# A change to a kernel

A Trainium2 kernel in raw Bass. Each change is traced through the code before it is run; then its result is given, and at the end why.

## The inputs

From the reference program:

~~~python
D_MODEL = 1024
BATCH = 1
SEQ = 512
DEPTH = 1
DEC_BATCH = 8
DEC_SEQ = 4
PAST_LEN = 4096
PAGE_SIZE = 128
N_HEADS_M = 4
HEAD_DIM_M = 256
D_MLSTM = N_HEADS_M * HEAD_DIM_M
MLSTM_CHUNK = 64
POOL_WINDOWS = (2, 4, 8, 16)
N_POOL_GROUPS = 4
POOL_GROUP_DIM = 128
D_POOL = N_POOL_GROUPS * POOL_GROUP_DIM
POOL_BUF = 15
N_EXPERTS = 16
N_EXPERT_GROUPS = 4
EXPERTS_PER_GROUP = N_EXPERTS // N_EXPERT_GROUPS
TOP_K = 2
D_EXPERT = 512
N_IN = 4 * D_MLSTM + 2 * N_HEADS_M + D_POOL + 2 * D_MODEL
ALPHA = (2 * DEPTH) ** 0.25
BETA = (8 * DEPTH) ** -0.25
LN_EPS = 1e-5
kernel_name = "xlstm_pool_moe_hybrid_step"
_drawn_inputs = setup_inputs
def setup_inputs(seed: int = 0) -> dict:
    key = jax.random.key(seed)
    ks = jax.random.split(key, 24)
    nrm = jax.random.normal
    H, dh = N_HEADS_M, HEAD_DIM_M
    forget_bias = jnp.linspace(3.0, 6.0, H)[None, :] + 0.1 * nrm(ks[7], (DEPTH, H))
    input_bias = 0.1 * nrm(ks[8], (DEPTH, H))
    return {
        "x_prompt": nrm(ks[0], (BATCH, SEQ, D_MODEL), jnp.float32),
        "x_sample": nrm(ks[1], (DEC_BATCH, DEC_SEQ, D_MODEL), jnp.float32),
        "state_C": nrm(ks[2], (DEPTH, DEC_BATCH, H, dh, dh), jnp.float32) * dh ** -0.5,
        "state_n": 0.5 * nrm(ks[3], (DEPTH, DEC_BATCH, H, dh), jnp.float32),
        "state_m": 0.5 * nrm(ks[4], (DEPTH, DEC_BATCH, H), jnp.float32),
        "state_pool": nrm(ks[5], (DEPTH, DEC_BATCH, POOL_BUF, D_POOL), jnp.float32),
        "w_in": nrm(ks[6], (DEPTH, D_MODEL, N_IN), jnp.float32) * D_MODEL ** -0.5,
        "b_gate": jnp.concatenate([input_bias, forget_bias], axis=-1).astype(jnp.float32),
        "hn_gain": 1.0 + 0.02 * nrm(ks[9], (DEPTH, H, dh), jnp.float32),
        "w_pool": nrm(ks[10], (DEPTH, N_POOL_GROUPS, POOL_GROUP_DIM, POOL_GROUP_DIM), jnp.float32) * POOL_GROUP_DIM ** -0.5,
        "pool_scale": 1.0 + 0.1 * nrm(ks[11], (DEPTH, D_POOL), jnp.float32),
        "w_proj_a": nrm(ks[12], (DEPTH, D_MLSTM, D_MODEL), jnp.float32) * D_MLSTM ** -0.5,
        "w_proj_b": nrm(ks[13], (DEPTH, D_POOL, D_MODEL), jnp.float32) * D_POOL ** -0.5,
        "w_out": nrm(ks[14], (DEPTH, D_MODEL, D_MODEL), jnp.float32) * (BETA * D_MODEL ** -0.5),
        "ln1_g": 1.0 + 0.02 * nrm(ks[15], (DEPTH, D_MODEL), jnp.float32),
        "ln1_b": 0.02 * nrm(ks[16], (DEPTH, D_MODEL), jnp.float32),
        "ln2_g": 1.0 + 0.02 * nrm(ks[17], (DEPTH, D_MODEL), jnp.float32),
        "ln2_b": 0.02 * nrm(ks[18], (DEPTH, D_MODEL), jnp.float32),
        "w_router": nrm(ks[19], (D_MODEL, N_EXPERTS), jnp.float32) * D_MODEL ** -0.5,
        "b_router": 0.01 * nrm(ks[20], (N_EXPERTS,), jnp.float32),
        "w_e_gate": nrm(ks[21], (DEPTH, N_EXPERTS, D_MODEL, D_EXPERT), jnp.float32) * D_MODEL ** -0.5,
        "w_e_up": nrm(ks[22], (DEPTH, N_EXPERTS, D_MODEL, D_EXPERT), jnp.float32) * D_MODEL ** -0.5,
        "w_e_down": nrm(ks[23], (DEPTH, N_EXPERTS, D_EXPERT, D_MODEL), jnp.float32) * (BETA * D_EXPERT ** -0.5),
    }
def setup_inputs(seed=0):
    import zlib
    import numpy as np
    out = dict(_drawn_inputs(seed))
    spreads = {}
    factors = {}
    for name, (base, spread) in spreads.items():
        noise = np.random.default_rng([zlib.crc32(name.encode()), seed]).standard_normal(out[name].shape)
        drawn = base * np.exp(spread * noise) if base else spread * noise
        out[name] = __import__('jax').numpy.asarray(drawn.astype(out[name].dtype))
    for name, factor in factors.items():
        out[name] = (out[name] * factor).astype(out[name].dtype)
    return out
~~~

## The kernel

This version passes the check below. Parts that the changes do not touch are left out, as marked.

~~~python
from contextlib import ExitStack
import concourse.bass as bass
from concourse import mybir
ALU = mybir.AluOpType
ACT = mybir.ActivationFunctionType
F32 = mybir.dt.float32
F32R = mybir.dt.float32r
BF16 = mybir.dt.bfloat16
I32 = mybir.dt.int32
U32 = mybir.dt.uint32
AX = mybir.AxisListType
P = 128
DM = 1024
SEQ, DB, DT = 512, 8, 4
NS = DB * DT
N = SEQ + NS
PT = SEQ // P
NT = PT + 1
HALF = N // 2
H, DH = 4, 256
NG, GD, BUF = 4, 128, 15
NE, EG, DE = 16, 4, 512
KT = DM // P
VW = DH + 2
ALPHA = 2.0 ** 0.25
# ... lines 26 to 29 left out
ROWS = [P] * PT + [NS]
# ... lines 31 to 43 left out
def _wide_order():
# ... lines 45 to 59 left out
    order += [("XT", NT - 1)]
    return {unit: i for i, unit in enumerate(order)}
Z = _wide_order()
J_WO = Z["WO", 0]
T_COL, T_SIL, T_N, T_HEAD, T_POOL, T_PREV, T_POUT, T_NOUT, T_LOGIT, T_POS = (
# ... lines 65 to 71 stand in the diff
        self.sem, self.base, self.count, self.per, self.turn = sem, 0, 0, 0, 0
    def value(self):
        return self.turn * self.per + (self.base + self.count) if self.per else self.base + self.count
    def mark(self, ins):
        ins.then_inc(self.sem, 1)
# ... lines 77 to 80 left out
    def end(self, turns):
        assert self.count == self.per, (self.count, self.per)
        self.base, self.count, self.per, self.turn = self.base + self.per * turns, 0, 0, 0
def build(nc, consts, x_prompt, x_sample, state_C, state_n, state_m, state_pool, w_in, b_gate, hn_gain, w_pool,
          pool_scale, w_proj_a, w_proj_b, w_out, ln1_g, ln1_b, ln2_g, ln2_b, w_router, b_router, w_e_gate, w_e_up,
          w_e_down, y_prompt, y_sample, C_prompt, n_prompt, m_prompt, pool_prompt, C_sample, n_sample, m_sample,
          pool_sample):
    ctx = ExitStack()
    sems = {}
    def sem(name):
# ... lines 91 to 96 stand in the diff
    cursor = [at0]
    WIDTH = {F32: 4, F32R: 4, BF16: 2, I32: 4, U32: 4}
    def place(name, shape, dt, offset):
        return nc.alloc_sbuf_tensor_at(name, shape, dt, offset=offset)
# ... lines 101 to 105 left out
    def keep(name, shape, dt=F32):
        t = place(name, shape, dt, cursor[0])
        cursor[0] += size(shape, dt)
        return t
# ... lines 110 to 113 left out
    def lay(start, end, *items):
        out = []
        for name, shape, dt in items:
            out.append(place(name, shape, dt, start))
            start += size(shape, dt)
        assert start <= end, (items[-1][0], start - end)
        return out
# ... lines 121 to 130 left out
    seq4 = keep("seq4", [P, 2])
    rep4 = keep("rep4", [H, 3, P])
    wm = keep("wm", [P, H, 2])
    gain = keep("gain", [P, KT])
    pscale = keep("pscale", [P, NG])
# ... lines 136 to 143 stand in the diff
    den = keep("den", [P, 2, NT])
    hst = keep("hst", [P, NT, 6])
    hmv = keep("hmv", [P, NT, 2])
    hve = keep("hve", [P, NT])
    hrs = keep("hrs", [P, NT])
# ... lines 149 to 159 left out
    XW = KT * N + 96
    r_xt = region(2 * XW * 4)
    r_ht = region(KT * N * 4)
    r1 = region(73088)
    end = cursor[0]
    assert end <= limit, (end - limit)
    r_moe = r1 + 31744
    XT_END, HT_END = r_xt + 2 * XW * 4, r1
    x_hi, x_lo = lay(r_xt, XT_END, ("x_hi", [P, XW], F32R), ("x_lo", [P, XW], F32R))
    (ht,) = lay(r_ht, HT_END, ("ht", [P, KT, N], F32))
    (xn,) = lay(r1, end, ("xn", [P, NT, DM], F32))
    li, lf, bcum, g_r, m_r, mt, nm, em = lay(r_ht, HT_END, *[(f"row_{n}", [H, N], F32) for n in
                                             ("li", "lf", "b", "g", "m", "mt", "nm", "em")])
    w_r = lf
# ... lines 174 to 182 stand in the diff
    r_sg = r1 + 13568 + size([P, NT, VW])
    sg0, sg1, sg2, sg3, wp, spn = lay(
        r_sg, r_moe, ("sg0", [P, N], F32), ("sg1", [P, N], F32), ("sg2", [P, N], F32), ("sg3", [P, N], F32),
        ("wp", [P, NG, GD], F32), ("spn", [DB * BUF, NG * GD], F32))
    sga, sgb = lay(r_moe, end, ("sga", [P, N], F32), ("sgb", [P, N], F32))
# ... lines 188 to 201 left out
    x1, lng, lnb = lay(r_xt, XT_END, ("x1", [P, NT, DM], F32), ("lng", [P, DM], F32), ("lnb", [P, DM], F32))
# ... lines 203 to 211 left out
    rsm, rk, before_b, ones_b, gates_ab, dest_f, dx, cnt_v, ovf, incl, obase, zero16, idx_f, ovx, tok_bf, dest_i, idx_i, idx_c, ctl = lay(
# ... lines 213 to 218 left out
    xg0, xg1, xgh0, xgh1, xgl0, xgl1, gs, hs, ys0, ys1, oh2 = lay(
        r_moe, end, ("xg0", [P, DM], F32), ("xg1", [P, DM], F32), ("xgh0", [P, KT, P], F32R),
        ("xgh1", [P, KT, P], F32R), ("xgl0", [P, KT, P], F32R), ("xgl1", [P, KT, P], F32R), ("gs", [P, DE], F32),
        ("hs", [P, DE], F32), ("ys0", [P, DM], F32), ("ys1", [P, DM], F32), ("oh2", [P, 2, NT, P], BF16))
    lg, pr, tmp_r, sel, gate, pos = lay(
# ... lines 224 to 229 stand in the diff
    def expert_slot(n):
        s = n % EXPERT_SLOTS
        return (split_hi[:, s, :], split_lo[:, s, :]) if s < SPLIT_SLOTS else (last_hi[:], last_lo[:])
    ya_rows = place("ya_rows", [P, PT, DM], F32, at_hi)
# ... lines 234 to 237 left out
    psum = ctx.enter_context(nc.psum_tensor("psum", [P, 8, 512], F32))
# ... lines 239 to 244 left out
    def narrow(j):
        return psum[:, 4 + j % 2, :]
    def halves(j):
        return wide(j)[:, :, 0:HALF]
    id_in, cst_in, par_in, gate_in, wg_in, nn_in, spn_in, wp_in, x1in, ln_in, wr_in = (
        sem(n) for n in (
            "id_in", "cst_in", "par_in", "gate_in", "wg_in", "nn_in", "spn_in", "wp_in", "x1in", "ln_in", "wr_in"))
# ... lines 252 to 257 stand in the diff
    z_done, t_done, h_done = sem("z_done"), sem("t_done"), sem("h_done")
    z_free = [sem("z_free0"), sem("z_free1")]
    t_free = [sem("t_free0"), sem("t_free1")]
    h_free = [sem(f"h_free{i}") for i in range(4)]
    x_done, x_lo_ok = sem("x_done"), sem("x_lo_ok")
    x_hi_ok, wgh_ok, wgl_ok, wgz_ok = (sem(n) for n in ("x_hi_ok", "wgh_ok", "wgl_ok", "wgz_ok"))
    dve, act, pool = sem("dve_step"), sem("act_step"), sem("pool_step")
# ... lines 265 to 273 stand in the diff
                         "gl_ok", ))
    mt2_ok, mix_ok, mxh_ok, mxl_ok = (
        sem(n) for n in ("mt2_ok", "mix_ok", "mxh_ok", "mxl_ok"))
    lv_ok, lr_ok, x1_out, x1_ok = (sem(n) for n in ("lv_ok", "lr_ok", "x1_out", "x1_ok"))
    sh_ok, se_ok, sel_ok, slot_ok, oh_ok, ix_done, idx_ok, xa_ok, bf_ok = (
        sem(n) for n in ("sh_ok", "se_ok", "sel_ok", "slot_ok", "oh_ok", "ix_done", "idx_ok", "xa_ok", "bf_ok"))
    xt_done, xgh_ok, xgl_ok, w_used, sig_ok, hs_ok, hi_done, hth_ok, htl_ok, ya_ok, yd_ok, y_out = (
        sem(n) for n in ("xt_done", "xgh_ok", "xgl_ok", "w_used", "sig_ok", "hs_ok", "hi_done", "hth_ok",
                         "htl_ok", "ya_ok", "yd_ok", "y_out"))
    g_in = [sem("g_in0"), sem("g_in1")]
    ys_out = [sem("ys_out0"), sem("ys_out1")]
    oh2_ok, ix2_done, ix2_ok, held_ok = (sem(n) for n in ("oh2_ok", "ix2_done", "ix2_ok", "held_ok"))
    y15_out, last_out = sem("y15_out"), sem("last_out")
    ya_in = [sem(f"ya_in{i}") for i in range(NT)]
    yb_in = [sem(f"yb_in{i}") for i in range(NT)]
    xal_ok, dve_tail = sem("xal_ok"), sem("dve_tail")
    dg_ok, xa2_ok, pc_ok, pf_ok = (sem(n) for n in ("dg_ok", "xa2_ok", "pc_ok", "pf_ok"))
    v2_ok, r2_ok, n2_ok, bias_out = (sem(n) for n in ("v2_ok", "r2_ok", "n2_ok", "bias_out"))
# ... lines 292 to 294 left out
    def z_evacuated(eng, j):
        eng.wait_ge(z_free[j % 2], j // 2 + 1)
    def t_room(eng, j):
        if j >= 2:
            eng.wait_ge(t_free[j % 2], j // 2)
# ... lines 300 to 311 stand in the diff
    def h_evac(eng, h, n):
        eng.wait_ge(state_free(n), states_before(h, n) + 1)
# ... lines 314 to 330 left out
    def dense_split_hi(eng, c):
        eng.wait_ge(raw_in[c % RAW_SLOTS], 16 * (c // RAW_SLOTS + 1))
        if c >= SPLIT_SLOTS:
            eng.wait_ge(z_done, chunk_end(c - SPLIT_SLOTS) + 1)
        nc.scalar.copy(split_hi[:, c % SPLIT_SLOTS, :], raw[:, c % RAW_SLOTS, :]).then_inc(w_hi, 1)
# ... lines 336 to 356 left out
    whole = lambda c: slice(c * P, (c + 1) * P)
# ... lines 358 to 360 left out
    def _(sp):
        def load_chunk(c, src, k=KT):
# ... lines 363 to 365 left out
            dst = raw[:, s, :].rearrange("p (k n) -> p k n", k=k)
            sp.dma_start(dst, src).then_inc(raw_in[s], 16)
        def win(col_, n=256):
            return w_in[0][:, col_:col_ + n].rearrange("(k p) n -> p k n", p=P)
        def load_state(h):
# ... lines 371 to 379 stand in the diff
                sp.dma_start(C_sample[0][:, h, dt * P:(dt + 1) * P, :].rearrange("b p e -> p b e"),
                             cb[:, :, dt, 0:DH]).then_inc(c_out, 16)
# ... lines 382 to 393 left out
        def dense_chunk(c):
            if c < C_O:
                src = win((c % 3) * DM + (c // 3) * DH)
            elif c < C_U:
                src = win(3 * DM + 256 * (c - C_O))
            elif c < C_O3:
                src = win(u0 + 256 * (c - C_U))
            else:
                src = (win(3 * DM + 768), win(g0), win(g0 + DM))[c - C_O3]
# ... lines 403 to 405 left out
        for h in range(H):
            dense_chunk(3 * h + 8)
            if h == 0:
                with nc.allow_non_contiguous_dma(reason="one number for each head and sequence"):
# ... lines 410 to 416 stand in the diff
                store_sample_state(h)
# ... lines 418 to 424 left out
        sp.wait_ge(t_done, T_HEAD + 4 * T_PER_HEAD - 1)
# ... lines 426 to 429 left out
        w_a = w_proj_a[0].rearrange("(k p) n -> p k n", p=P)
# ... lines 431 to 439 stand in the diff
        load_chunk(C_PB + 1, w_b[:, :, 512:1024], k=4)
# ... lines 441 to 449 left out
        sp.wait_ge(z_done, J_WO)
        sp.wait_ge(y_out, 32)
        sp.wait_ge(y15_out, 16)
        for i in range(PT):
            sp.dma_start(x1[:, i, :], x_prompt[0, i * P:(i + 1) * P, :]).then_inc(x1in, 16)
        sp.dma_start(x1[0:NS, PT, :], x_sample.rearrange("b t d -> (b t) d")).then_inc(x1in, 16)
        sp.dma_start(lng[:], ln1_g[0].partition_broadcast(P)).then_inc(ln_in, 16)
        sp.dma_start(lnb[:], ln1_b[0].partition_broadcast(P)).then_inc(ln_in, 16)
        def expert_chunk(slot, n_wait, wt, e, half):
            if n_wait is not None:
                sp.wait_ge(w_lo, n_wait)
            if wt is w_e_down:
                dst = raw2[:, slot, :].rearrange("p (k n) -> p k n", k=2)
                src = wt[0][bass.ds(e, 1)].rearrange("o (p k) n -> p (o k) n", p=P)[:, 2 * half:2 * half + 2, :]
            else:
                dst = raw2[:, slot, :].rearrange("p (k n) -> p k n", k=4)
                src = wt[0][bass.ds(e, 1)].rearrange("o (p k) n -> p (o k) n", p=P)[:, 4 * half:4 * half + 4, :]
            sp.dma_start(dst, src).then_inc(raw2_in[slot], 16)
# ... lines 468 to 471 left out
        for n in range(2):
# ... lines 473 to 484 stand in the diff
                                            (w_e_gate, 0), (w_e_gate, 1))):
# ... lines 486 to 507 left out
        sp.wait_ge(n_out, 64)
# ... lines 509 to 512 left out
    def _(pl):
# ... lines 514 to 516 left out
        with nc.allow_non_contiguous_dma(reason="eight gate columns and small parameters"):
# ... lines 518 to 528 left out
        for b in range(0, XTRA, 4):
            pl.dma_start(y_slots[(NE + b) * P:(NE + b + 4) * P, :].rearrange("(b p) d -> p b d", p=P),
                         x_hi[:, 0:4 * DM].bitcast(F32).rearrange("p (b d) -> p b d", b=4)).then_inc(y_out, 16)
        pl.dma_start(y_slots[(NE - 1) * P:NE * P, :], x_hi[:, 0:DM].bitcast(F32)).then_inc(y15_out, 16)
        for h in range(H):
            pl.wait_ge(var_ok, h + 1)
            nc.gpsimd.tensor_tensor(hrs[:], hve[:], minus_half, ALU.pow).then_inc(rstd_ok, 1)
# ... lines 536 to 554 left out
            pl.dma_start(y_slots[e * P:(e + 1) * P, :], ys[e % 2][:]).then_inc(ys_out[e % 2], 16)
# ... lines 556 to 561 stand in the diff
        pl.wait_ge(y_out, 32)
# ... lines 563 to 600 left out
        for i in range(NT):
# ... lines 602 to 606 left out
            dst = y_prompt[0, i * P:(i + 1) * P, :] if i < PT else y_sample.rearrange("b t d -> (b t) d")
            pl.dma_start(dst, x1[0:r, i, :], accum_op=ALU.add).then_inc(outs, 16)
    @block.scalar
    def _(ac):
# ... lines 611 to 613 left out
        for i in range(NT):
            r = ROWS[i]
            ac.wait_ge(x_done, i + 1)
            src = startup(i).rearrange("p b (q t) -> p (b q) t", q=4)[:, :, 0:r]
# ... lines 618 to 660 left out
        for q, row in enumerate((g_r, em, w_r)):
# ... lines 662 to 669 left out
        for h in range(H):
            j = Z["B", h]
            ac.wait_ge(z_done, j + 1)
            nc.scalar.copy(two(bm[:, h, :]), halves(j)).then_inc(z_free[j % 2], 1)
        dense_split_hi(ac, 5)
        def decay(h):
            ac.wait_ge(diag_ok, h + 1)
# ... lines 677 to 683 left out
            nc.scalar.activation(ps_[:], ps_[:], ACT.Exp).then_inc(e_ok, 1)
        def heads_out(h):
            for c in range(2):
                j = Z["S", h, c]
                ac.wait_ge(z_done, j + 1)
                dst, scale = ht[:, 2 * h + c, :], ch[h % 2][:, 15 + c:16 + c]
                nc.scalar.activation(dst[:, 0:SEQ], wide(j)[:, 0, :], ACT.Copy, scale=scale)
# ... lines 691 to 702 stand in the diff
            if ct >= 2:
                ac.wait_ge(gl_ok, ct - 1)
            nc.scalar.activation(two(s[:]), halves(j), ACT.Sigmoid).then_inc(z_free[j % 2], 1)
        def gate_high(ct):
            ac.wait_ge(hg_ok, ct + 1)
            nc.scalar.copy(gh[:, ct, :], o_gate[ct][:]).then_inc(gh_ok, 1)
        for h in range(H - 1):
            decay(h)
            ac.wait_ge(t_done, T_HEAD + T_PER_HEAD * h + 7)
            ac.wait_ge(qm_ok, h + 1)
# ... lines 713 to 719 stand in the diff
            sample_values(h + 1)
# ... lines 721 to 726 left out
        ac.wait_ge(t_done, T_HEAD + T_PER_HEAD * h + 7)
        ac.wait_ge(qm_ok, h + 1)
        gate_sig(1)
# ... lines 730 to 736 stand in the diff
        gate_high(3)
# ... lines 738 to 743 stand in the diff
        ac.wait_ge(gl_ok, 6)
        for g in range(NG):
            j = Z["U", g]
            ac.wait_ge(z_done, j + 1)
# ... lines 748 to 761 left out
        def mix_sig(t, q):
            j = Z["M", t, q]
            ac.wait_ge(z_done, j + 1)
# ... lines 765 to 806 left out
        def expert_hi(n, used_sem, used, in_more=0, slot=None):
# ... lines 808 to 810 left out
            nc.scalar.copy(hi, raw2[:, n % MOE_SLOTS, :]).then_inc(w_hi, 1)
        def evac_x1t(i):
            r, j = ROWS[i], Z["XT", i]
            ac.wait_ge(z_done, j + 1)
            src = wide(j).rearrange("p b (q t) -> p (b q) t", q=4)[:, :, 0:r]
            nc.scalar.copy(x1t[i % 2][:, :, 0:r], src).then_inc(z_free[j % 2], 1)
# ... lines 817 to 824 left out
        expert_hi(2, z_done, Z["T", NT - 1] + 1)
# ... lines 826 to 834 stand in the diff
            nc.scalar.copy(hth[:], psum[:, 6, :].rearrange("p (q t) -> p q t", q=4)).then_inc(hth_ok, 1)
        def gate_sigmoid():
            nc.scalar.activation(gs[:], psum[:, 2, :], ACT.Sigmoid).then_inc(sig_ok, 1)
        def store_half(e):
# ... lines 839 to 844 stand in the diff
        ac.wait_ge(xt_done, 2)
# ... lines 846 to 851 left out
        def turn(e, odd, last=False, y_used=None):
# ... lines 853 to 863 left out
                    expert_hi(n0 - 2 + j, w_used, 6 * e + (j - 1), more)
# ... lines 865 to 870 stand in the diff
        turn(1, True)
        turn(2, False)
        with ac.Fori(1, NE // 2 - 1) as t:
            turn(2 * t + 1, True, y_used=(ys_out[0], 16 * t))
# ... lines 875 to 905 left out
    def _(ve_):
# ... lines 907 to 917 left out
        for i in range(NT):
            r = ROWS[i]
            ve_.wait_ge(x_hi_ok, i + 1)
            dst = lambda t: t[:, 0:KT * N].rearrange("p (k t) -> p k t", k=KT)[:, :, i * P:i * P + r]
            src = startup(i).rearrange("p b (q t) -> p (b q) t", q=4)[:, :, 0:r]
# ... lines 923 to 969 left out
        ve_.wait_ge(t_done, T_COL + 1)
        cols = narrow(T_COL)[:, 0:3 * NT * H].rearrange("p (q i h) -> p q i h", q=3, i=NT)
        v.tensor_copy(col[:], cols).then_inc(t_free[T_COL % 2], 1)
        ve_.wait_ge(t_done, T_SIL + 1)
        v.tensor_copy(sb40[:].rearrange("p h n -> p (h n)"), narrow(T_SIL)[:, 0:H * (NS + DB)]
                      ).then_inc(t_free[T_SIL % 2], 1)
        ve_.wait_ge(t_done, T_N + 1)
        v.tensor_copy(ntr[:].rearrange("p c b h -> p (c b h)"), narrow(T_N)[:, 0:2 * NS]).then_inc(t_free[T_N % 2], 1)
# ... lines 978 to 990 left out
        dense_split_lo(ve_, 4)
# ... lines 992 to 997 stand in the diff
        def gate_mult(ct):
            z_evacuated(ve_, Z["O", ct])
            z_evacuated(ve_, Z["S", ct // 2, ct % 2])
# ... lines 1001 to 1005 left out
        def decay_start(h):
# ... lines 1007 to 1013 left out
            for i in range(PT):
                v.scalar_tensor_tensor(pb[:, PB_AT[i]:PB_AT[i] + P], bm[:, h, i * P:i * P + P], c[:, i:i + 1],
                                       const("causal"), ALU.add, ALU.add)
            v.scalar_tensor_tensor(ps_[:], bm[0:NS, h, SEQ:N], c[0:NS, PT:PT + 1], const("causal_s", NS),
                                   ALU.add, ALU.add).then_inc(diag_ok, 1)
# ... lines 1019 to 1024 stand in the diff
                                       None, ALU.mult)
            last.then_inc(t_free[j % 2], 1)
        def sample_queries(h):
            if h:
                ve_.wait_ge(c_upd, h)
            v.tensor_copy(cb[:, :, :, DH:DH + 1].rearrange("p b c o -> p b (c o)"),
                          ntr[:, :, :, h].rearrange("p c b -> p b c")).then_inc(n_ok, 1)
# ... lines 1032 to 1035 left out
            last.then_inc(qm_ok, 1)
        def sample_keys(h):
            j = T_HEAD + T_PER_HEAD * h + 2
            ve_.wait_ge(t_done, j + 1)
            v.tensor_tensor(kwm[:], bc(narrow(j)[:, 0:DH], 1, [P, 2, DH]), bc(wm[:, h, :], 2, [P, 2, DH]), ALU.mult)
            ve_.wait_ge(e_ok, h + 1)
            v.tensor_tensor(ps_[:], narrow(j)[0:NS, DH:DH + NS], ps_[:], ALU.mult).then_inc(t_free[j % 2], 1)
        def scores(h, i):
            j = T_HEAD + T_PER_HEAD * h + 3 + i
            w = SEQ - i * P
            ve_.wait_ge(t_done, j + 1)
            d = pb[:, PB_AT[i]:PB_AT[i] + w]
            v.tensor_tensor(d, narrow(j)[:, 0:w], d, ALU.mult).then_inc(t_free[j % 2], 1)
        def normalised(h, i):
            j, r = T_HEAD + T_PER_HEAD * h + 7 + i, P
            ve_.wait_ge(t_done, j + 1)
# ... lines 1052 to 1055 left out
            v.tensor_scalar(hh[0:r, i, :], narrow(j)[0:r, 0:DH], den[0:r, 1, i:i + 1], None, ALU.mult
                            ).then_inc(t_free[j % 2], 1)
# ... lines 1058 to 1066 stand in the diff
            v.tensor_scalar(hve[:], hmv[:, :, 1:2].rearrange("p i o -> p (i o)"), EPS, None, ALU.add
# ... lines 1068 to 1074 stand in the diff
        def norm(h):
            ve_.wait_ge(rstd_ok, h + 1)
            for i in range(NT):
                last = v.tensor_scalar(hh[:, i, :], hh[:, i, :], hmv[:, i, 0:1], hrs[:, i:i + 1], ALU.subtract, ALU.mult)
# ... lines 1079 to 1085 stand in the diff
            decay_start(h)
            if h == 0:
                dense_split_lo(ve_, 5)
            keys(h, 0)
# ... lines 1090 to 1114 left out
            if last_head:
                gate_mult(3)
# ... lines 1117 to 1130 stand in the diff
                gate_mult(5)
                gate_low(4)
# ... lines 1133 to 1137 left out
        ve_.wait_ge(t_done, T_POOL + 1)
# ... lines 1139 to 1142 left out
        last.then_inc(t_free[T_POOL % 2], 1)
        t_evacuated(ve_, T_POOL)
        z_evacuated(ve_, Z["U", 2])
        z_evacuated(ve_, Z["U", 3])
        v.tensor_copy(po[:, :, 0:BUF], ext[:, :, SEQ:SEQ + BUF])
        for g in range(NG):
# ... lines 1149 to 1155 stand in the diff
        v.tensor_copy(pool_p[:], narrow(T_PREV)[0:BUF, :]).then_inc(t_free[T_PREV % 2], 1)
        ve_.wait_ge(t_done, T_POUT + 1)
        v.tensor_copy(pool_s[:], narrow(T_POUT)[0:DB * BUF, :]).then_inc(t_free[T_POUT % 2], 1)
        step(v.tensor_tensor(sbb[:, :, 3:EXT], sa[:, 1:4, 3:EXT], sa[:, 1:4, 1:EXT - 2], ALU.add))
# ... lines 1160 to 1166 stand in the diff
        gate_low(7)
        dense_split_lo(ve_, C_GA0 + 1)
# ... lines 1169 to 1219 left out
        v.tensor_copy(before_b[:], const("before"))
# ... lines 1221 to 1291 left out
        ve_.wait_ge(t_done, T_POS + 1)
# ... lines 1293 to 1295 left out
        def slots_of(g):
# ... lines 1297 to 1299 left out
                                       bc(tmp_r[:, i, e0:e1], 2, [P, e1 - e0, P]), ALU.is_equal)
            last.then_inc(oh_ok, 1)
        slots_of(0)
        v.tensor_copy(pos[:], places)
        def rows_of(g):
            e0, e1 = OH_FIRST[g], OH_FIRST[g + 1]
            ve_.wait_ge(ix_done, g + 1)
            step(v.tensor_copy(idx_f[:, 2 * e0:2 * e1], psum[:, 7, 2 * e0:2 * e1]))
            pair = idx_f[:, 2 * e0:2 * e1].rearrange("p (e q) -> p e q", q=2)
            v.scalar_tensor_tensor(idx_i[:, e0:e1].unsqueeze(2), pair[:, :, 1:2], float(P), pair[:, :, 0:1], ALU.mult,
                                   ALU.add).then_inc(idx_ok, 1)
        rows_of(0)
        slots_of(1)
        v.tensor_copy(cnt_v[:], narrow(T_POS)[:, NT * NE:(NT + 1) * NE])
        step(v.tensor_tensor(gate[:], pr[:], sel[:], ALU.mult))
        step(v.tensor_reduce(rsm[:, 0, 0:NT], gate[:], AX.X, ALU.add))
        step(v.tensor_scalar(rsm[:, 0, 0:NT], rsm[:, 0, 0:NT], 1e-37, None, ALU.max))
        step(v.reciprocal(rsm[:, 4, 0:NT], rsm[:, 0, 0:NT]))
# ... lines 1318 to 1382 left out
        def turn(e, odd, last=False, y_used=None):
# ... lines 1384 to 1394 left out
                    silu(e)
# ... lines 1396 to 1401 stand in the diff
        turn(1, True)
# ... lines 1403 to 1405 left out
        turn(3, True, y_used=(ys_out[0], 16))
        rows_of(3)
        slots_of(4)
        turn(4, False, y_used=(ys_out[1], 16))
        turn(5, True, y_used=(ys_out[0], 32))
        rows_of(4)
        slots_of(5)
        turn(6, False, y_used=(ys_out[1], 32))
        choice_gates()
        turn(7, True, y_used=(ys_out[0], 48))
        rows_of(5)
        turn(8, False, y_used=(ys_out[1], 48))
# ... lines 1418 to 1487 left out
    def _(pe):
        mm = nc.tensor.matmul
        ident = const("ident")
# ... lines 1491 to 1549 left out
        for q, row in enumerate((g_r, em, w_r)):
            for i in range(NT):
                at = (q * NT + i) * H
                src = row[:, i * P:i * P + P] if i < PT else rep4[:, q, :]
# ... lines 1554 to 1573 left out
        def heads_in(h):
            pe.wait_ge(hn_ok, h + 1)
            for c in range(2):
# ... lines 1577 to 1581 left out
                last.then_inc(z_done, 1)
        def keys_in(h, q):
# ... lines 1584 to 1595 left out
            last.then_inc(t_done, 1)
        def scores_in(h, i):
            j = T_HEAD + T_PER_HEAD * h + 3 + i
            t_room(pe, j)
            for c in range(2):
# ... lines 1601 to 1614 stand in the diff
            t_evacuated(pe, T_HEAD + T_PER_HEAD * h + 3 + t)
            for i in range(t + 1):
                at = PB_AT[i] + (t - i) * P
                last = mm(narrow(j)[:, 0:VW], pb[:, at:at + P], ve[:, i, :], start=i == 0, stop=i == t)
            last.then_inc(t_done, 1)
        def sample_rows_out(h):
# ... lines 1621 to 1623 left out
            pe.wait_ge(n_ok, h + 1)
            pe.wait_ge(qm_ok, h + 1)
# ... lines 1626 to 1633 left out
            last.then_inc(t_done, 1)
        def sample_state_in(h, u):
            b, c = u // 2, u % 2
            if u == 0:
# ... lines 1638 to 1644 stand in the diff
                   ).then_inc(h_done, 1)
# ... lines 1646 to 1651 left out
        for h in range(H):
# ... lines 1653 to 1665 left out
            scores_in(h, 1)
# ... lines 1667 to 1673 stand in the diff
            beside(h, 2, 1)
# ... lines 1675 to 1696 left out
        last.then_inc(t_done, 1)
        project(*gate_unit(6), x_hi, x_lo)
        pe.wait_ge(po_ok, 1)
        for j, a, n in ((T_PREV, 0, BUF), (T_POUT, BUF, rows)):
            t_room(pe, j)
            for g in range(NG):
                last = nc.tensor.transpose(narrow(j)[0:n, whole(g)], po[:, g, a:a + n], ident)
# ... lines 1704 to 1710 stand in the diff
        def pooled(g):
# ... lines 1712 to 1716 left out
            last.then_inc(z_done, 1)
# ... lines 1718 to 1769 left out
        def x1_columns(i):
# ... lines 1771 to 1776 left out
            last.then_inc(z_done, 1)
# ... lines 1778 to 1794 left out
            x1_columns(i - 1)
# ... lines 1796 to 1801 stand in the diff
        out = narrow(T_POS)
        chosen = selb[:].rearrange("p i e -> p (i e)")
        mm(out[:, 0:NE], before_b[:], chosen[:, 0:NE], start=True, stop=True)
        for k in range(1, NT + 1):
            mm(out[:, k * NE:(NT + 1) * NE], ones_b[:], chosen[:, 0:(NT + 1 - k) * NE], start=k == 1, stop=False)
        mm(out[:, NE:NT * NE], before_b[:], chosen[:, NE:NT * NE], start=False, stop=True).then_inc(t_done, 1)
        def rows_of(g):
            pe.wait_ge(oh_ok, g + 1)
            for e in range(OH_FIRST[g], OH_FIRST[g + 1]):
                for i in range(NT):
# ... lines 1812 to 1819 stand in the diff
            for k in range(KT):
                last = nc.tensor.transpose(out[:, k, :], cols[:, k, :], ident)
# ... lines 1822 to 1849 left out
        def hidden_in():
            cols = hs[:].rearrange("t (p k) -> t k p", k=4)
            for k in range(4):
# ... lines 1853 to 1858 stand in the diff
            pe.wait_ge(w_lo, C_MOE + n + 1)
# ... lines 1860 to 1868 left out
        def turn(e, odd, n0, next_rows, first=False):
# ... lines 1870 to 1999 left out
~~~

## The check

Each version is built for the chip and then run in the instruction-level simulator with its race detector on. The run must end, and the outputs must be finite and agree with the reference within bounds. A version can fail by a data race, a semaphore race, a deadlock, NaN or inf, wrong values, a read of memory that it has not written, or a refusal by the build. The simulator fills memory that was never written with NaN and refuses most reads of bytes that still belong to an earlier tile.

## Change 1, to the kernel above

~~~diff
--- before.py
+++ after.py
@@ -65,7 +65,9 @@
     0, 1, 2, 3, 51, 52, 53, 54, 55, 56)
 T_PER_HEAD = 12
 OH_FIRST = (0, 1, 4, 7, 10, 13, NE)
-H_PER_HEAD = 18
+H_PER_HEAD = 16
+KVW = PT * (DH + VW)
+PS_BANK = (6, 0, 1, 2, 3, 5, 6, 7)
 S_ROWS = NS // 4
 class Steps:
     def __init__(self, sem):
@@ -91,6 +93,7 @@
         sems[name] = ctx.enter_context(nc.semaphore(name))
         return sems[name]
     x1_rows = nc.dram_tensor("x1_rows", [N, DM], F32).ap()
+    kv_rows = nc.dram_tensor("kv_rows", [H, P, KVW], F32).ap()
     y_slots = nc.dram_tensor("y_slots", [(NE + XTRA) * P, DM], F32).ap()
     at0 = (nc.sbuf_base + 63) // 64 * 64
     limit = nc.sbuf_usable_end
@@ -136,8 +139,8 @@
     nn = keep("nn", [NS, DH])
     ntr = keep("ntr", [P, 2, DB, H])
     ch = [keep("ch0", [P, 32]), keep("ch1", [P, 32])]
-    ncols = keep("ncols", [P, 72])
-    nrows = keep("nrows", [72, P])
+    ncols = keep("ncols", [P, 64])
+    nrows = keep("nrows", [64, P])
     held = keep("held", [1, 1])
     warm = keep("warm", [1, 1])
     rsx = keep("rsx", [P, 1])
@@ -174,9 +177,8 @@
     qt, kt, kw = lay(r1, r1 + 13568, ("qt", [P, 2, N], F32), ("kt", [P, 2, SEQ + P], F32), ("kw", [P, PT, DH], F32))
     ve, kwm, pb, ps_ = lay(r1 + 13568, r_moe, ("ve", [P, NT, VW], F32), ("kwm", [P, 2, DH], F32),
                            ("pb", [P, 1280], F32), ("ps_", [NS, NS], F32))
-    bm, smk, qm, cp, cb, hh = lay(r_moe, end, ("bm", [P, H, N], F32), ("smk", [P, H, DB, NS], F32),
-                                  ("qm", [P, 2, DB, NS], F32), ("cp", [P, 2, VW], F32),
-                                  ("cb", [P, DB, 2, VW], F32), ("hh", [P, NT, DH], F32))
+    bm, smk, qm, cb, hh = lay(r_moe, end, ("bm", [P, H, N], F32), ("smk", [P, H, DB, NS], F32),
+                                  ("qm", [P, 2, DB, NS], F32), ("cb", [P, DB, 2, VW], F32), ("hh", [P, NT, DH], F32))
     wg_hi, wg_lo = lay(r1 + NT * DM * 4, end, ("wg_hi", [P, KT, P], F32R), ("wg_lo", [P, KT, P], F32R))
     gh = place("gh", [P, KT, N], F32R, r1)
     (gl,) = lay(r_ht, HT_END, ("gl", [P, KT, N], F32R))
@@ -224,6 +226,9 @@
         r_moe + 9 * DM * 4 + 2 * NT * P * 2, end,
         *[(n, [P, NT, NE], F32) for n in ("lg", "pr", "tmp_r", "sel", "gate", "pos")])
     dest = lg
+    *kv, cpa = lay(r_moe, r_moe + 9 * DM * 4 + 2 * NT * P * 2, *[(f"kv{h}", [P, KVW], F32) for h in range(H)],
+                   ("cpa", [P, 6, VW], F32))
+    cpb = place("cpb", [P, 2, VW], F32, r_xt + NT * DM * 4 + DM * 4)
     xg, xgh, xgl, ys = (xg0, xg1), (xgh0, xgh1), (xgl0, xgl1), (ys0, ys1)
     last_hi = place("last_hi", [P, CHUNK], F32R, at_raw)
     last_lo = place("last_lo", [P, CHUNK], F32R, at_raw + CHUNK * 4)
@@ -252,6 +257,7 @@
     x_in = [sem(f"x_in{i}") for i in range(NT)]
     raw_in = [sem(f"raw_in{i}") for i in range(RAW_SLOTS)]
     raw2_in = [sem(f"raw2_in{i}") for i in range(MOE_SLOTS)]
+    kv_out, kv_in, ps_done, ps_ok = (sem(n) for n in ("kv_out", "kv_in", "ps_done", "ps_ok"))
     c_in, c_out, cp_out, outs, m_out, n_out, pool_out = (
         sem(n) for n in ("c_in", "c_out", "cp_out", "outs", "m_out", "n_out", "pool_out"))
     w_hi, w_lo = sem("w_hi"), sem("w_lo")
@@ -265,9 +271,8 @@
     gate_m, gate_l, row_ok, em_ok, rows_dve = (
         sem(n) for n in ("gate_m", "gate_l", "row_ok", "em_ok", "rows_dve"))
     ready = sem("ready")
-    diag_ok, e_ok, n_ok, qm_ok, var_ok, rstd_ok, hn_ok, c_upd, cp_ok, = (
-        sem(n) for n in ("diag_ok", "e_ok", "n_ok", "qm_ok", "var_ok", "rstd_ok", "hn_ok", "c_upd", "cp_ok",
-                         ))
+    diag_ok, e_ok, n_ok, qm_ok, var_ok, rstd_ok, hn_ok, c_upd = (
+        sem(n) for n in ("diag_ok", "e_ok", "n_ok", "qm_ok", "var_ok", "rstd_ok", "hn_ok", "c_upd"))
     sv_ok = sem("sv_ok")
     pt_ok, po_ok, pbh_ok, hg_ok, gh_ok, gl_ok, = (
         sem(n) for n in ("pt_ok", "po_ok", "pbh_ok", "hg_ok", "gh_ok",
@@ -300,12 +305,13 @@
     def t_evacuated(eng, j):
         eng.wait_ge(t_free[j % 2], j // 2 + 1)
     def state_bank(n):
-        return (6, 7, 4, 5)[n if n < 2 else (n - 2) % 4]
+        return (6, 7, 4, 5)[n % 4]
     def states_before(h, n):
-        q = n if n < 2 else (n - 2) % 4
-        return (5 * h + (0 if n < 2 else 1 + (n - 2) // 4)) if q < 2 else 4 * h + (n - 2) // 4
+        return 4 * h + n // 4
     def state_free(n):
-        return h_free[n if n < 2 else (n - 2) % 4]
+        return h_free[n % 4]
+    def prompt_state(g):
+        return psum[:, PS_BANK[g], 128:128 + VW], cpa[:, g, :] if g < 6 else cpb[:, g - 6, :]
     def h_room(eng, h, n):
         if states_before(h, n):
             eng.wait_ge(state_free(n), states_before(h, n))
@@ -371,9 +377,26 @@
             for dt in range(2):
                 src = state_C[0][:, h, dt * P:(dt + 1) * P, :].rearrange("b p e -> p b e")
                 sp.dma_start(cb[:, :, dt, 0:DH], src).then_inc(c_in, 16)
-        def store_prompt_state(h):
-            sp.wait_ge(cp_ok, h + 1)
-            sp.dma_start(C_prompt[0, 0, h].rearrange("(t p) e -> p t e", p=P), cp[:, :, 0:DH]).then_inc(cp_out, 16)
+        def store_keys_values(h):
+            t_evacuated(sp, T_HEAD + T_PER_HEAD * h)
+            t_evacuated(sp, T_HEAD + T_PER_HEAD * h + 1)
+            sp.dma_start(kv_rows[h, :, 0:PT * DH], kw[:].rearrange("p i d -> p (i d)")).then_inc(kv_out, 16)
+            z_evacuated(sp, Z["V", h])
+            sp.dma_start(kv_rows[h, :, PT * DH:KVW], ve[:, 0:PT, :].rearrange("p i e -> p (i e)")).then_inc(kv_out, 16)
+        def load_keys_values():
+            sp.wait_ge(z_done, Z["T", NT - 1] + 1)
+            sp.wait_ge(kv_out, 32 * H)
+            for h in range(H):
+                sp.dma_start(kv[h][:], kv_rows[h]).then_inc(kv_in, 16)
+        def store_prompt_states():
+            for h in range(H):
+                sp.wait_ge(ps_ok, 2 * h + 2)
+                src = cpa[:, 2 * h:2 * h + 2, :] if h < 3 else cpb[:]
+                sp.dma_start(C_prompt[0, 0, h].rearrange("(t p) e -> p t e", p=P), src[:, :, 0:DH]).then_inc(cp_out, 16)
+            with nc.allow_non_contiguous_dma(reason="one number for each row of a state"):
+                dst = n_prompt[0, 0].rearrange("h (t p) -> p (h t)", p=P)
+                sp.dma_start(dst[:, 0:6].unsqueeze(2), cpa[:, :, DH:DH + 1]).then_inc(n_out, 16)
+                sp.dma_start(dst[:, 6:8].unsqueeze(2), cpb[:, :, DH:DH + 1]).then_inc(n_out, 16)
         def store_sample_state(h):
             sp.wait_ge(c_upd, h + 1)
             for dt in range(2):
@@ -410,7 +433,7 @@
                     sp.wait_ge(rows_dve, 1)
                     sp.dma_start(m_prompt[0].rearrange("o h -> h o"), mout[:, DB:DB + 1]).then_inc(m_out, 16)
                     sp.dma_start(m_sample[0].rearrange("b h -> h b"), mout[:, 0:DB]).then_inc(m_out, 16)
-            store_prompt_state(h)
+            store_keys_values(h)
             dense_chunk(3 * h + 9)
             dense_chunk(3 * h + 10)
             if h < H - 1:
@@ -431,9 +454,8 @@
         load_chunk(C_PB, w_b[:, :, 0:512], k=4)
         t_evacuated(sp, T_NOUT)
         for dt in range(2):
-            sp.dma_start(n_prompt[0, 0][:, dt * P:(dt + 1) * P], nrows[4 * dt:4 * dt + 4, :]).then_inc(n_out, 16)
             sp.dma_start(n_sample[0][:, :, dt * P:(dt + 1) * P].rearrange("b h d -> (b h) d"),
-                         nrows[8 + 32 * dt:40 + 32 * dt, :]).then_inc(n_out, 16)
+                         nrows[32 * dt:32 + 32 * dt, :]).then_inc(n_out, 16)
         t_evacuated(sp, T_POUT)
         sp.dma_start(pool_prompt[0, 0], pool_p[:]).then_inc(pool_out, 16)
         sp.dma_start(pool_sample[0].rearrange("b j c -> (b j) c"), pool_s[:]).then_inc(pool_out, 16)
@@ -473,12 +495,15 @@
             expert_chunk(4 + n, None, w_e_gate, 1, n)
         def store_rows():
             for i in range(NT):
+                if i == 3:
+                    load_keys_values()
                 sp.wait_ge(x1_ok, i + 1)
                 r = ROWS[i]
                 sp.dma_start(x1_rows[i * P:i * P + r, :], x1[0:r, i, :]).then_inc(x1_out, 16)
         store_rows()
         sp.wait_ge(x1_out, 16 * NT)
         sp.dma_start(lng[:], ln2_g[0].partition_broadcast(P)).then_inc(ln_in, 16)
+        store_prompt_states()
         sp.wait_ge(g_in[0], 16)
         with sp.Fori(1, NE - 1) as e:
             for j, (wt, half) in enumerate(((w_e_up, 0), (w_e_up, 1), (w_e_down, 0), (w_e_down, 1),
@@ -556,6 +581,7 @@
         pl.wait_ge(y15_out, 16)
         pl.wait_ge(idx_ok, 1)
         pl.wait_ge(x1_out, 16 * NT)
+        pl.wait_ge(ps_done, 2)
         gather(0)
         pl.wait_ge(idx_ok, 2)
         gather(1)
@@ -691,12 +717,6 @@
                 mine = wide(j)[:, 1, 0:4 * (NS + S_ROWS)].rearrange("p (g n) -> p g n", g=4)[:, :, 0:S_ROWS]
                 nc.scalar.activation(dst[:, SEQ:N].rearrange("p (g n) -> p g n", g=4), mine, ACT.Copy, scale=scale
                                      ).then_inc(z_free[j % 2], 1)
-        def prompt_state(h):
-            if h:
-                ac.wait_ge(cp_out, 16 * h)
-            for dt in range(2):
-                ac.wait_ge(h_done, H_PER_HEAD * h + dt + 1)
-                nc.scalar.copy(cp[:, dt, :], psum[:, state_bank(dt), 0:VW]).then_inc(state_free(dt), 1)
         def gate_sig(ct):
             j, s = Z["O", ct], o_gate[ct]
             ac.wait_ge(z_done, j + 1)
@@ -713,7 +733,6 @@
             query(h + 1, 0)
             query(h + 1, 1)
             dense_split_hi(ac, 3 * h + 6)
-            prompt_state(h)
             key(h + 1, 0)
             key(h + 1, 1)
             dense_split_hi(ac, 3 * h + 7)
@@ -730,7 +749,6 @@
         gate_high(0)
         gate_high(1)
         dense_split_hi(ac, C_U)
-        prompt_state(h)
         gate_sig(2)
         gate_high(2)
         gate_sig(3)
@@ -738,6 +756,7 @@
         dense_split_hi(ac, C_U + 1)
         gate_sig(4)
         gate_sig(5)
+        ac.wait_ge(kv_out, 32 * H)
         gate_high(4)
         gate_high(5)
         dense_split_hi(ac, C_O3)
@@ -826,9 +845,10 @@
         expert_hi(3, z_done, Z["T", NT - 1] + 1)
         nc.scalar.activation(warm[:], const("ones", 1)[:, 0:1], ACT.Sigmoid)
         ac.wait_ge(x1_out, 16 * NT)
-        for i in range(NT):
-            r = ROWS[i]
-            nc.scalar.mul(x1[0:r, i, :], x1[0:r, i, :], ALPHA).then_inc(xal_ok, 1)
+        for g in range(2 * H):
+            src, dst = prompt_state(g)
+            ac.wait_ge(ps_done, g + 1)
+            nc.scalar.copy(dst, src).then_inc(ps_ok, 1)
         def split_x(e):
             nc.scalar.copy(xgh[e % 2][:], wide(0).rearrange("p b (q t) -> p (b q) t", q=4)).then_inc(xgh_ok, 1)
         def split_h():
@@ -839,6 +859,9 @@
             nc.scalar.copy(ys[e % 2][:, 0:512], psum[:, 4, :]).then_inc(ya_ok, 1)
         ac.wait_ge(xt_done, 1)
         split_x(0)
+        for i in range(NT):
+            r = ROWS[i]
+            nc.scalar.mul(x1[0:r, i, :], x1[0:r, i, :], ALPHA).then_inc(xal_ok, 1)
         expert_hi(4, w_used, 1)
         ac.wait_ge(w_used, 2)
         gate_sigmoid()
@@ -865,6 +888,9 @@
             ac.wait_ge(w_used, 6 * e + 4)
             if y_used is not None:
                 ac.wait_ge(*y_used)
+            if y_used is None:
+                ac.wait_ge(cp_out, 16 * H)
+                ac.wait_ge(n_out, 64)
             store_half(0 if odd else 1)
             ac.wait_ge(hi_done, e + 1)
             split_h()
@@ -992,6 +1018,8 @@
         def values(h):
             j = Z["V", h]
             ve_.wait_ge(z_done, j + 1)
+            if h:
+                ve_.wait_ge(kv_out, 32 * h)
             v.tensor_copy(ve[:, 0:PT, 0:DH], wide(j).rearrange("p b (q n) -> p (b q) n", q=2)
                           ).then_inc(z_free[j % 2], 1)
         values(0)
@@ -1019,6 +1047,8 @@
         def keys(h, q):
             j = T_HEAD + T_PER_HEAD * h + q
             ve_.wait_ge(t_done, j + 1)
+            if h:
+                ve_.wait_ge(kv_out, 32 * h)
             for k in range(2):
                 i = 2 * q + k
                 last = v.tensor_scalar(kw[:, i, :], narrow(j)[:, k * DH:(k + 1) * DH], ch[h % 2][:, 10 + i:11 + i],
@@ -1058,9 +1088,6 @@
             t_evacuated(ve_, j)
             step(v.bn_stats(hst[0:r, i, :], hh[0:r, i, :]))
         def variance(h):
-            h_evac(ve_, h, 1)
-            v.tensor_copy(ncols[:, 0:8].rearrange("p (c h) -> p c h", c=2)[:, :, h:h + 1], cp[:, :, DH:DH + 1]
-                          ).then_inc(cp_ok, 1)
             for i in range(NT):
                 last = v.bn_aggr(hmv[:, i, :], hst[:, i, :])
             step(last)
@@ -1068,7 +1095,7 @@
                             ).then_inc(var_ok, 1)
         def states(h, first, end_):
             for n in range(first, end_):
-                b, c = 2 * ((n - 2) % 4) + (n - 2) // 8, (n - 2) // 4 % 2
+                b, c = 2 * (n % 4) + n // 8, n // 4 % 2
                 ve_.wait_ge(h_done, H_PER_HEAD * h + n + 1)
                 v.scalar_tensor_tensor(cb[:, b, c, :], cb[:, b, c, :], ch[h % 2][:, 17 + b:18 + b],
                                        psum[:, state_bank(n), 0:VW], ALU.mult, ALU.add).then_inc(state_free(n), 1)
@@ -1079,7 +1106,7 @@
             last.then_inc(hn_ok, 1)
         def states_end(h):
             h_evac(ve_, h, H_PER_HEAD - 1)
-            v.tensor_copy(ncols[:, 8:72].rearrange("p (c b h) -> p b c h", c=2, b=DB)[:, :, :, h:h + 1],
+            v.tensor_copy(ncols[:, 0:64].rearrange("p (c b h) -> p b c h", c=2, b=DB)[:, :, :, h:h + 1],
                           cb[:, :, :, DH:DH + 1]).then_inc(c_upd, 1)
         for h in range(H):
             last_head = h == H - 1
@@ -1117,14 +1144,14 @@
                 gate_low(3)
             normalised(h, 4)
             variance(h)
-            states(h, 2, 6)
+            states(h, 0, 4)
             norm(h)
-            states(h, 6, 10)
+            states(h, 4, 8)
             dense_split_lo(ve_, C_U + 1 if last_head else 3 * h + 7)
-            states(h, 10, 14)
+            states(h, 8, 12)
             if not last_head:
                 values(h + 1)
-            states(h, 14, H_PER_HEAD)
+            states(h, 12, H_PER_HEAD)
             states_end(h)
             if last_head:
                 gate_mult(4)
@@ -1149,7 +1176,6 @@
             last = v.tensor_copy(po[:, g, BUF:].rearrange("p (b t) -> p b t", b=DB), seqs(ext, g)[:, :, DT:DT + BUF])
         last.then_inc(po_ok, 1)
         ve_.wait_ge(c_out, 32 * H)
-        ve_.wait_ge(cp_out, 16 * H)
         ve_.wait_ge(z_done, Z["S", H - 1, 1] + 1)
         step(v.tensor_tensor(sa[:, :, 1:EXT], ext[:, :, 1:EXT], ext[:, :, 0:EXT - 1], ALU.add))
         ve_.wait_ge(t_done, T_PREV + 1)
@@ -1160,7 +1186,7 @@
         step(v.tensor_tensor(sa[:, 2:4, 7:EXT], sbb[:, 1:3, 7:EXT], sbb[:, 1:3, 3:EXT - 4], ALU.add))
         step(v.tensor_tensor(sbb[:, 2, 15:EXT], sa[:, 3, 15:EXT], sa[:, 3, 7:EXT - 8], ALU.add))
         ve_.wait_ge(t_done, T_NOUT + 1)
-        v.tensor_copy(nrows[:], narrow(T_NOUT)[0:72, 0:P]).then_inc(t_free[T_NOUT % 2], 1)
+        v.tensor_copy(nrows[:], narrow(T_NOUT)[0:64, 0:P]).then_inc(t_free[T_NOUT % 2], 1)
         gate_mult(6)
         gate_mult(7)
         gate_low(6)
@@ -1396,6 +1422,9 @@
             ve_.wait_ge(w_used, 6 * e + 4)
             if y_used is not None:
                 ve_.wait_ge(*y_used)
+            if y_used is None:
+                ve_.wait_ge(cp_out, 16 * H)
+                ve_.wait_ge(n_out, 64)
             store_half(0 if odd else 1)
             ve_.wait_ge(hth_ok, e + 1)
             h_low()
@@ -1601,14 +1630,6 @@
                 last = mm(narrow(j)[:, 0:SEQ - i * P], kt[:, c, i * P:i * P + P], qt[:, c, i * P:SEQ], start=c == 0,
                           stop=c == 1)
             last.then_inc(t_done, 1)
-        def prompt_state_in(h):
-            z_evacuated(pe, Z["V", h])
-            t_evacuated(pe, T_HEAD + T_PER_HEAD * h + 1)
-            for c in range(2):
-                h_room(pe, h, c)
-                for i in range(PT):
-                    last = mm(psum[:, state_bank(c), 0:VW], kw[:, i, whole(c)], ve[:, i, :], start=i == 0, stop=i == PT - 1)
-                last.then_inc(h_done, 1)
         def rows_out(h, t):
             j = T_HEAD + T_PER_HEAD * h + 7 + t
             t_room(pe, j)
@@ -1638,7 +1659,7 @@
                 t_evacuated(pe, T_HEAD + T_PER_HEAD * h + 10)
                 t_evacuated(pe, T_HEAD + T_PER_HEAD * h + 11)
             for g in range(4):
-                n = 2 + 4 * u + g
+                n = 4 * u + g
                 h_room(pe, h, n)
                 rows = slice(g * NS, (g + 1) * NS)
                 mm(psum[:, state_bank(n), 0:VW], kwm[rows, b, whole(c)], ve[rows, PT, :], start=True, stop=True
@@ -1667,7 +1688,6 @@
             scores_in(h, 2)
             beside(h, 1, 1)
             scores_in(h, 3)
-            prompt_state_in(h)
             rows_out(h, 0)
             beside(h, 2, 0)
             rows_out(h, 1)
@@ -1704,7 +1724,7 @@
             last.then_inc(t_done, 1)
         t_room(pe, T_NOUT)
         pe.wait_ge(c_upd, H)
-        nc.tensor.transpose(narrow(T_NOUT)[0:72, 0:P], ncols[:], ident).then_inc(t_done, 1)
+        nc.tensor.transpose(narrow(T_NOUT)[0:64, 0:P], ncols[:], ident).then_inc(t_done, 1)
         project(*gate_unit(7), x_hi, x_lo)
         def gate_of_mix(q):
             project(Z["M", 0, q], C_GA0 + q // 2, (q % 2) * P, x_hi, x_lo)
@@ -1796,6 +1816,24 @@
         logits_in(NT - 2)
         x1_columns(NT - 1)
         logits_in(NT - 1).then_inc(t_done, 1)
+        def prompt_states(first, end_):
+            for n in range(first, end_):
+                g, i = divmod(n, PT)
+                h, c = divmod(g, 2)
+                if n % (2 * PT) == 0:
+                    pe.wait_ge(kv_in, 16 * (h + 1))
+                if n == 5 * PT:
+                    t_evacuated(pe, T_LOGIT)
+                if n == 6 * PT:
+                    pe.wait_ge(ps_ok, 1)
+                keys = kv[h][:, i * DH + c * P:i * DH + c * P + P]
+                values = kv[h][:, PT * DH + i * VW:PT * DH + (i + 1) * VW]
+                last = mm(prompt_state(g)[0], keys, values, start=i == 0, stop=i == PT - 1)
+                if i == PT - 1:
+                    last.then_inc(ps_done, 1)
+        z_evacuated(pe, Z["XT", NT - 2])
+        z_evacuated(pe, Z["XT", NT - 1])
+        prompt_states(0, 12)
         pe.wait_ge(bf_ok, 1)
         pe.wait_ge(sel_ok, 1)
         t_room(pe, T_POS)
@@ -1812,8 +1850,11 @@
                     last = mm(psum[:, 7, 2 * e:2 * e + 2], onehot[:, i, e - OH_FIRST[g], :], tok_bf[:, 2 * i:2 * i + 2],
                               start=i == 0, stop=i == NT - 1)
             last.then_inc(ix_done, 1)
+        prompt_states(12, 16)
         rows_of(0)
+        prompt_states(16, 23)
         rows_of(1)
+        prompt_states(23, 4 * 2 * H)
         def rows_in(e):
             out = wide(0).rearrange("p b (q t) -> p (b q) t", q=4)
             cols = xg[e % 2][:].rearrange("t (p k) -> t k p", k=KT)
@@ -1853,6 +1894,7 @@
                 last = nc.tensor.transpose(psum[:, 6, k * P:(k + 1) * P], cols[:, k, :], ident)
             last.then_inc(hi_done, 1)
         pe.wait_ge(g_in[0], 16)
+        pe.wait_ge(ps_ok, 3)
         rows_in(0)
         pe.wait_ge(xgh_ok, 1)
         for n in range(4):
~~~

### Trace

1. The diff, in order.
 - `H_PER_HEAD` goes 18 to 16. `KVW` = 4*(256+258) = 2056. `PS_BANK` is new.
 - DRAM scratch `kv_rows` is new.
 - `ncols`/`nrows` shrink from 72 to 64.
 - `cp` leaves the `r_moe` layout, so `cb` and `hh` move down.
 - `kv0..kv3` and `cpa` sit at `r_moe`; `cpb` sits in `lnb`'s place.
 - Semaphores `kv_out`, `kv_in`, `ps_done`, `ps_ok` are added; `cp_ok` goes.
 - State indexing becomes `n % 4` and `n // 4`.
 - SP stores keys and values per head, loads them in `store_rows`, and stores the prompt states.
 - Pool waits `ps_done` 2.
 - ACT loses the per-head copy, gains a `kv_out` wait and eight copies, and scales `x1` later.
 - ACT and DVE turns gain `cp_out`/`n_out` waits.
 - DVE gains `kv_out` waits, and its index ranges shift.
 - PE drops `prompt_state_in` and adds `prompt_states` in five calls.

2. Sample-state numbering. `n = 4*u + g` runs 0..15 for u = 0..3. Banks for n=0..3 are 6, 7, 4, 5, and n=15 is bank 5. `states_before(1, 0)` = 4: head 0 released that bank at n = 0, 4, 8, 12, four times. DVE decodes `b = 2*(n%4)+n//8`, `c = n//4%2`; n=15 gives b=7, c=1, which is the old mapping for n=17. DVE ranges 0-4, 4-8, 8-12, 12-16 cover all 16. Banks 4 and 5 still follow `t_evacuated` for outputs 10 and 11. Consistent.

3. `ncols` now holds c*32 + b*4 + h in 64 columns. Transposed rows `32*dt .. 32*dt+32` match `(b h)`. Every `ncols` column is written by four `states_end` calls before `pe.wait_ge(c_upd, H)`. Closed.

4. `kv_out`. Does a later store supply a wait's increments? For head h, SP stores `kw` after `keys(h,0)` and `keys(h,1)` are evacuated, then `ve`. DVE `values(1)` waits 32, which is both stores of head 0. Store 1 needs `keys(1,*)`, which runs on DVE after `values(1)`. Only head 0's two stores can produce 32; head 3's waits need 96 in the same way. ACT and the loads wait 128, the total. Overwrites of `kw` and `ve` are covered.

5. Does `gh` overwrite stored data? `kw` starts at r1 + 4352 + 5120 = r1 + 9472. `gh` slices are 2176 bytes: slice 3 ends at 8704 and slice 4 ends at 10880. `ac.wait_ge(kv_out, 32 * H)` stands before `gate_high(4)`. Closed. It makes no cycle in the printed lines: SP's head-3 store waits for keys and values, which precede these gate steps.

6. Space. One `kv` is 8224 bytes; four are 32896; `cpa` adds 6192, giving 39088. The bound is 36864 + 2560 = 39424. It fits with 336 bytes left. `cpb` takes 2064 of `lnb`'s 4096 bytes.

7. Aliases. `xg0` and `xg1` take 0..8192 of the area, inside `kv0`; `pl.wait_ge(ps_done, 2)` covers head 0's two groups. `xgh0` and later buffers follow `xt_done`, which PE gives after every prompt matmul. `ys1` (32768..36864) overlaps `cpa`; the first turns wait `cp_out` 64 and `n_out` 64, both full totals (four C stores; two sample and two prompt n stores). `cpb` is written after `x1_out` reaches 80, past the first layer norm. The `ext`/`sa` placements beside the shifted `cb` are left out; no verdict rests on them.

8. `kv_in`. The loads are:
`for h in range(H): sp.dma_start(kv[h][:], kv_rows[h]).then_inc(kv_in, 16)`.
No wait separates them, so four DMAs are in flight on one semaphore. PE has `if n % (2 * PT) == 0: pe.wait_ge(kv_in, 16 * (h + 1))`: n=0 waits 16, n=8 waits 32, n=16 waits 48, n=24 waits 64.
Does 16 mean that `kv0` has landed? Each `kv` DMA spans 128 partitions, so up to sixteen engines each add one. Under the Trainium skill's page "DMA: Bandwidth & Descriptors", two DMAs in flight sharing a semaphore can let such a wait pass before the earlier one has landed, and completion is not FIFO per issuing engine. Value 16 can be 12 from `kv0` plus 4 from `kv1`, or all of `kv1`.

9. Does another wait order it? PE first takes `z_evacuated(pe, Z["XT", NT - 2])` and `Z["XT", NT - 1]`. These follow `x1_ok` work, not the loads. SP issues the loads at i == 3 and never waits for `kv_in`. The matmul at n=0 reads `kv[0]` straight after the wait of 16. Only n=24, with 64, is exact. The waits at 16, 32 and 48 are each reachable by differing increments. The suspicion stands: a wait that different increments can meet, with an unordered read behind it.

10. For contrast, `x_in`, `raw_in`, `raw2_in`, `g_in`, `ya_in` and `yb_in` are one semaphore per buffer, while `x1_out`, `kv_out`, `cp_out` and `n_out` are waited for at totals or at settled points. `kv_in` is the exception among the new waits.

11. PSUM banks. g = 0..7 use banks 6, 0, 1, 2, 3, 5, 6, 7, columns 128..386, within 512 fp32. Bank 5 held T_LOGIT (55 is odd), and n=20 waits for its evacuation. Bank 6 is reused at n=24 after `ps_ok` 1. Banks 0 and 1 are rewritten by `rows_in(0)` after `ps_ok` 3, and banks 2 and 3 after `xgh_ok` 1, which follows all eight ACT copies. Closed.

12. Bank 7. `prompt_states(23, 32)` writes it at n=28..31, right after PE's `rows_of(1)`. DVE's second `rows_of` reads `psum[:, 7, 2:8]` after `ix_done` 2. Does PE wait for that read? The printed PE lines hold no `idx_ok` wait, and `ps_ok` 1 says nothing of DVE. The bytes are disjoint (columns 2..7 against 128 up), but the Trainium skill's PSUM page counts different addresses in one bank and quadrant as a collision. This is possible. ACT's copy of g7 could likewise meet that DVE read.

13. Values. `keys` = `kw[:, i, c*128 ...]` and `values` = `ve[:, i, :]` match the removed matmul's operands, and `ve`'s columns DH.. are stored too. `dst[:, 0:6]` against `cpa` in order 2h+t matches `(h t)`. The new x1 scaling still gives `xal_ok` five times. No value fault.

14. Weighing. Numbering, space and the scratch round trip close. First met is `kv_in`: `pe.wait_ge(kv_in, 16)` with four unordered DMAs on the semaphore, present on every schedule as an ambiguous wait. Bank 7 comes later and is only possible. The forecast is a semaphore race on `kv_in`; a pass would need the check to treat these loads as finishing in issue order.

Verdict before the run: it fails with a semaphore race (chance of passing: 23 in 100).

### Result

The version failed with a semaphore race.

~~~text
SemaphoreRace: PE (I-7753) waits for semaphore $126 kv_in >= 16, which can be met by SP (I-357) (incremented it to 16) and also by SP (I-360) (incremented it to 64): on hardware the wait may pass after either.
~~~

## Trying a fix

Steps 8 and 9 found it: SP's four unordered `kv` loads all raise `kv_in`, so PE's wait for 16 can be met by SP I-357, reaching 16, or I-360, reaching 64. The waits for 32 and 48 share the slip. One wait for the total counts every load and adds no semaphore.

~~~diff
--- before.py
+++ after.py
@@ -1821,6 +1821,6 @@
                 g, i = divmod(n, PT)
                 h, c = divmod(g, 2)
-                if n % (2 * PT) == 0:
-                    pe.wait_ge(kv_in, 16 * (h + 1))
+                if n == 0:
+                    pe.wait_ge(kv_in, 16 * H)
                 if n == 5 * PT:
                     t_evacuated(pe, T_LOGIT)
~~~

The wait for 64 needs every increment of `kv_in`, and all later prompt matmuls follow it on PE. SP issues the four loads without needing a prompt matmul, so no cycle appears in the printed lines. Space and counts stay as they are. The main risks are the bank 7 overlap of step 12 and a conflict with a left-out tenant of the `kv` area, either of which this error may have hidden. Chance of passing: 72 in 100.

The patched version failed with a data race.

~~~text
PsumBankConflict: PSUM bank conflict (core 0): DVE READ(psum) and the earlier PE WRITE(psum) both use PSUM bank 7, partitions 0-31, and nothing orders them: the earlier instruction is PE instruction #4197 and engine DVE is only synchronized with PE instructions through #4188. Two engines may not access one 2048-byte PSUM bank within the same 32-partition quadrant at the same time, reads included and whether or not their bytes overlap (here partitions 0-127 on PE and 0-127 on DVE): the bank is one single-ported RAM per partition and the hardware does not arbitrate. On trn2 the NEFF runs to completion and NRT reports TRAINIUM_NC_ERROR_TYPE_PSUM_COLLISION (NRT_EXEC_COMPLETED_WITH_ERR, code 1004), a colliding read can return corrupted data and a colliding Activation or DVE write is mostly dropped; measured for every pairing of a PE write, an Activation read or write and a DVE read or write in one block, clean across quadrants and across banks. Order the two with a semaphore wait, or put them on different banks. (neuron-cc's scheduler fences such pairs, in a pass concourse does not run; T
~~~

### A second try, on top of the first

The first fault is gone, and the one step 12 thought possible shows. The message sets a DVE read of bank 7 against PE write #4197, with DVE synchronized only through PE #4188. After `rows_of(1)`, PE issues nine matmuls, n = 23 to 31; if #4188 is its last, #4197 is n = 31, the end of group 7. `PS_BANK` puts that group in bank 7, where DVE's `rows_of` still reads columns 2 to 7. Disjoint columns do not help. A wait on `idx_ok` for 2 would rest on where a left-out line places that DVE call and might deadlock. Group 7 can use bank 0: ACT's second copy frees it from group 1, so n = 28 needs `ps_ok` 2. Then `rows_in(0)`, which overwrites bank 0, needs `ps_ok` 8.

~~~diff
--- before.py
+++ after.py
@@ -68,5 +68,5 @@
 H_PER_HEAD = 16
 KVW = PT * (DH + VW)
-PS_BANK = (6, 0, 1, 2, 3, 5, 6, 7)
+PS_BANK = (6, 0, 1, 2, 3, 5, 6, 0)
 S_ROWS = NS // 4
 class Steps:
@@ -1827,4 +1827,6 @@
                 if n == 6 * PT:
                     pe.wait_ge(ps_ok, 1)
+                if n == 7 * PT:
+                    pe.wait_ge(ps_ok, 2)
                 keys = kv[h][:, i * DH + c * P:i * DH + c * P + P]
                 values = kv[h][:, PT * DH + i * VW:PT * DH + (i + 1) * VW]
@@ -1895,5 +1897,5 @@
             last.then_inc(hi_done, 1)
         pe.wait_ge(g_in[0], 16)
-        pe.wait_ge(ps_ok, 3)
+        pe.wait_ge(ps_ok, 2 * H)
         rows_in(0)
         pe.wait_ge(xgh_ok, 1)
~~~

Bank 7 now holds only the index rows, and both tenants of bank 0 are copied before their successors write. ACT's second copy needs only `ps_done` 2, and its eighth only group 7, so the new waits close no cycle; the `ps_ok` total stays eight. What remains is a hidden conflict after this point, in the reuse of the `kv`, `cpa` or `cpb` bytes by left-out lines. Chance of passing: 77 in 100.

The patched version passed the check.

The pass bears out both repairs in the simulator; the patched version was not run on a chip. It cures both faults, though the hunks of the last try were not tested apart. It gives up an overlap: head 0's matmuls wait for all four loads, and `rows_in(0)` for eight copies instead of three. "needs only `ps_done` 2" is false: ACT also stands behind `x1_out` 80.

## Why change 1 failed

Two rules decide the case. By the Trainium skill's "DMA: Bandwidth & Descriptors", up to sixteen engines finish independently and each adds one, and completion is not FIFO per issuing engine. So DMAs in flight on one semaphore can fill each other's count, and only the full total was exact. Before the change no loads of this kind existed: PE read `kw` and `ve` after DVE's evacuations. A chip could be harmed too: the matmul could read bytes of `kv[0]` that have not landed. The page reports such stale reads on trn2.

The second rule is the skill's PSUM page: two engines may not use one bank within the same quadrant at once, at whatever columns. Before the change, `oh_ok` kept PE's second group of index rows behind DVE's read of the first. After `rows_of(1)` no prompt matmul wrote bank 7; `prompt_states(23, 4 * 2 * H)` did so with no such wait.

The trace in hindsight. Steps 8 and 9 decided the first fault, and the message confirms both.

Step 12 was right to doubt bank 7. The first run ended before that point, and the second one confirmed the missing order between PE's write and DVE's read. The message does not name the DVE read; that it is the one in DVE's second `rows_of` is inferred from the bank and the PE numbers, since that call stands in a left-out line. Step 14 ranked it as "only possible", and the "Closed" of step 11 does not hold for bank 7. The other pair of step 12, ACT's copy of group 7 against the DVE read, was not reported by itself; the patched version moves that copy to bank 0 as well.

Step 1 is false in one count. It says that PE adds `prompt_states` "in five calls", but the diff adds four: (0, 12), (12, 16), (16, 23) and (23, 4 * 2 * H). Nothing in the verdict rests on it.

Step 7 left the `ext`/`sa` placements open, on left-out lines. The patched version passed with them unchanged.

To carry over. When a change issues several DMA loads without waits between them, check whether they share a semaphore and whether any wait is for less than the full total. Wait for the total, give each buffer that is waited for separately its own semaphore, or order the increments that the wait does not count after the wait or after the increments that it counts. When a change puts new work into a PSUM bank, look for an order against every other engine's access to that bank in the same 32-partition quadrant, at whatever columns.
